# A change to a kernel

A Trainium2 kernel in raw Bass. Each change is traced through the code before it is run; then its result is given, and at the end why.

## The inputs

From the reference program:

~~~python
D_MODEL = 1024
BATCH = 1
SEQ = 256
DEPTH = 1
CONV_WIDTH = 512
CONV_KERNEL = 31
N_HEADS = 8
QK_NOPE_DIM = 64
QK_ROPE_DIM = 32
V_HEAD_DIM = 64
Q_LORA_RANK = 384
KV_LORA_RANK = 256
ROPE_THETA = 10000.0
Q_BLOCK = 128
QK_HEAD_DIM = QK_NOPE_DIM + QK_ROPE_DIM
MLA_WIDTH = N_HEADS * V_HEAD_DIM
D_FF = 2816
FFN_KERNEL = 3
N_BRANCHES = 2
NORM_EPS = 1e-6
IN_SPLITS = (2 * CONV_WIDTH, Q_LORA_RANK, KV_LORA_RANK, QK_ROPE_DIM, N_BRANCHES * D_MODEL)
D_IN = 2 * CONV_WIDTH + Q_LORA_RANK + KV_LORA_RANK + QK_ROPE_DIM + N_BRANCHES * D_MODEL
DEPTH_2 = 2
CHUNK = 64
RMS_EPS = 1e-6
POOL_WINDOWS = (2, 4, 8, 16)
N_POOL_GROUPS = len(POOL_WINDOWS)
POOL_WIDTH = D_MODEL // 2
POOL_GROUP = POOL_WIDTH // N_POOL_GROUPS
CONV_CH = D_MODEL // 2
CONV_K = 3
MIX_IN0 = POOL_WIDTH + 3 * CONV_CH
HEAD_DIM = 64
N_Q_HEADS = D_MODEL // HEAD_DIM
N_KV_HEADS = 2
Q_PER_KV = N_Q_HEADS // N_KV_HEADS
WINDOW = 128
WINDOW_CHUNKS = -(-WINDOW // CHUNK)
N_BUCKETS = 32
MAX_DISTANCE = 128
def setup_inputs(seed=0):
    out = dict(first_inputs(seed))
    for name, value in second_inputs(seed + 1).items():
        if name != "x":
            out[name + "_2"] = value
    return out
def setup_inputs(seed=0):
    import zlib
    import numpy as np
    out = dict(_drawn_inputs(seed))
    spreads = {}
    factors = {'conv_ln_b': 2.702,
     'q_norm_g': 8.0,
     'kv_norm_g': 3.246,
     'ev_norm_ffn_2': 3.09,
     'od_norm_mix_2': 3.952,
     'od_sinks_2': 64.0,
     'od_b_o_2': 10.242,
     'od_norm_ffn_2': 2.67,
     'final_norm_2': 23.222,
     'od_b_qkv_2': 3.76}
    for name, (base, spread) in spreads.items():
        noise = np.random.default_rng([zlib.crc32(name.encode()), seed]).standard_normal(out[name].shape)
        drawn = base * np.exp(spread * noise) if base else spread * noise
        out[name] = __import__('jax').numpy.asarray(drawn.astype(out[name].dtype))
    for name, factor in factors.items():
        out[name] = (out[name] * factor).astype(out[name].dtype)
    return out
~~~

## The kernel

This version passes the check below. Parts that the changes do not touch are left out, as marked.

~~~python
import concourse.bass as bass
from concourse import mybir
from contextlib import ExitStack
import numpy as np
P = 128
T = 256
D = 1024
KD = D // P
CW = 512
TAPS = 31
PADC = TAPS // 2
QR, KVR = 384, 256
# ... lines 13 to 23 left out
EPS = 1e-6
SCALE1 = float(96) ** -0.5
SCALE2 = float(64) ** -0.5
class Plan:
# ... lines 28 to 31 left out
        self.at = {}
# ... lines 33 to 36 left out
    def put(self, width, matrix, row, cols):
        if self.used + width > GW:
            self.fresh()
        off = self.used
        self.fill[-1].append((off, width, matrix, row, cols))
        self.used += width
# ... lines 43 to 47 left out
def spread(first, count, before=0, after=0):
    return [-1] * before + list(range(first, first + count)) + [-1] * after
def make_plan():
    p = Plan()
    at = p.at
# ... lines 53 to 58 left out
    rope0 = kv0 + KVR
# ... lines 60 to 63 left out
    for i in range(KVR // P):
# ... lines 65 to 77 left out
    for k in range(KVR // P):
        p.put(512, "w_ukv", k * P, values)
    at["v1"] = len(p.jobs)
    for t in range(2):
        p.jobs.append([(g, k * 512, k) for k in range(KVR // P)])
    head_jobs = {}
    def heads(a, b):
        p.fresh()
        for h in range(a, b):
# ... lines 87 to 89 left out
            p.tile("w_ukv", KVR // P, spread(h * P, 64, 0, 64))
# ... lines 91 to 102 left out
        at[name] = len(p.jobs)
        for i in range(ntiles):
            p.tile(matrix, ktiles, spread(i * P, P), whole)
    linear("mla_out", "w_mla_out", 4, KD)
# ... lines 107 to 131 left out
    for kv in range(2):
        p.tile("od_w_qkv_2", KD, spread(1024 + kv * 64, 64) * 2)
# ... lines 134 to 142 left out
AT = PLAN.at
# ... lines 144 to 146 left out
WHOLE = [0] + list(range(PLAN.jobs[AT["v1"]][0][0], PLAN.jobs[AT["mla_out"]][0][0]))
# ... lines 148 to 204 left out
SQ = {"x": 0, "q": 8, "kv": 11, "ln": 13, "h2": 17, "f": 25, "h4": 33, "od": 41}
STAT_OF = {SQ["h2"]: 1, SQ["f"]: 6, SQ["h4"]: 7, SQ["od"]: 8}
# ... lines 207 to 213 left out
def program(nc, wall, x_d, params_d, consts_d, pos_d, onehot_d, relb_d, poolw_d, recip_d, fgain_d,
# ... lines 215 to 217 left out
    MUL, ADD, SUB, MAX = ALU.mult, ALU.add, ALU.subtract, ALU.max
    ctx = ExitStack()
    with ctx:
        top = [(nc.sbuf_base + 63) // 64 * 64]
        def place(name, shape, dt, at=None):
# ... lines 223 to 241 left out
        rlat = place("rlat", [P, T], f32)
        rsq = place("rsq", [P, T], f32)
        ssum = place("ssum", [P, T], f32)
        var = place("var", [P, T], f32)
        par = place("par", [P, NPARAM], f32)
        con = place("con", [P, NCONST], f32)
        ones = place("ones", [P, P], f32)
# ... lines 249 to 349 left out
        bank = [psum[:, i, :] for i in range(8)]
        ident = con[:, CC["ident"]:CC["ident"] + P]
        before = con[:, CC["before"]:CC["before"] + P]
# ... lines 353 to 364 left out
        sq_done, stat_done, stat_read = sem("sq_done"), sem("stat_done"), sem("stat_read")
# ... lines 366 to 372 left out
        xg1_done, values_zeroed = sem("xg1_done"), sem("values_zeroed")
# ... lines 374 to 382 left out
        ang_ready, rope_sin, rope_ready = sem("ang_ready"), sem("rope_sin"), sem("rope_ready")
        ang_step = sem("ang_step")
# ... lines 385 to 470 left out
        def _(pool):
            pool.memset(ones[:], 1.0).then_inc(ones_set, 1)
            steps = [0]
            def add(dst, a, b, done):
                nc.gpsimd.tensor_tensor(dst, a, b, ADD).then_inc(done, 1)
            def sum_squares(first):
                for c in range(1, KD):
                    pool.wait_ge(sq_done, first + c + 1)
                    if c == 1:
                        if steps[0]:
                            pool.wait_ge(stat_done, STAT_OF[first])
                        add(ssum[:], sq[:, 0, :], sq[:, 1, :], pool_step)
                    else:
                        pool.wait_ge(pool_step, steps[0])
                        add(ssum[:], ssum[:], sq[:, c, :], summed if c == KD - 1 else pool_step)
                    steps[0] += c < KD - 1
            sum_squares(SQ["x"])
            turned_by = [0]
            def angle(ins):
                ins.then_inc(ang_step, 1)
                turned_by[0] += 1
                pool.wait_ge(ang_step, turned_by[0])
            po = nc.gpsimd
            a0, a1, a2 = ang[:, 0, :], ang[:, 1, :], ang[:, 2, :]
            pool.wait_ge(con_loaded, 32)
            angle(po.tensor_copy(a0, posi[:]))
            angle(po.tensor_scalar(a0, a0, con[:, CC["inv_freq"]:CC["inv_freq"] + 1], None, MUL))
            MAGIC = 12582912.0
            angle(po.tensor_scalar(a1, a0, float(1 / (2 * np.pi)), MAGIC, MUL, ADD))
            angle(po.tensor_scalar(a1, a1, MAGIC, None, SUB))
            two_pi = 2 * np.pi
            c1 = 6.28125
            c2 = float(np.float32(round((two_pi - c1) * 2 ** 22) / 2 ** 22))
            c3 = float(np.float32(two_pi - c1 - c2))
            for part in (c1, c2, c3):
                angle(po.tensor_scalar(a2, a1, -part, None, MUL))
                angle(po.tensor_tensor(a0, a2, a0, ADD))
            PI = 3.1415925
            angle(po.tensor_scalar(a1, a0, PI, -PI, ALU.min, MAX))
            po.tensor_scalar(a2, a1, 0.0, None, MAX)
            angle(po.tensor_scalar(a0, a1, 0.0, None, ALU.min))
            angle(po.tensor_tensor(a2, a2, a0, SUB))
            po.tensor_scalar(a2, a2, -1.0, float(np.pi / 2), MUL, ADD).then_inc(ang_ready, 1)
            pool.wait_ge(rope_sin, 2)
            pool.memset(tq[0:64, :], 1.0)
            angle(po.tensor_copy(cosb[:], ropet[:, 1, :]))
            angle(po.tensor_scalar(sinb[:], ropet[:, 0, :], con[:, CC["sign"]:CC["sign"] + 1], None, MUL))
            po.tensor_copy(tq[64:96, :], cosb[64:96, :])
            po.tensor_copy(tq[96:128, :], sinb[96:128, :]).then_inc(rope_ready, 1)
            pool.wait_ge(stat_done, 3)
            pool.memset(vpad1[:], 0.0).then_inc(values_zeroed, 1)
            pool.wait_ge(m_sum, KD)
            pool.dma_start(onehot[:], onehot_d).then_inc(table_loaded, 16)
            pool.dma_start(relb[:], relb_d).then_inc(table_loaded, 16)
            sum_squares(SQ["h2"])
            pool.memset(zeros[:], 0.0).then_inc(zeros_set, 1)
            pool.wait_ge(zeros_set, 1)
            pool.dma_start(rows_in[P:, :].rearrange("(b p) d -> p b d", p=P),
                           zeros[:].rearrange("p (a d) -> p a d", a=1).broadcast_to([P, 2 * NE + 1, D])
                           ).then_inc(rows_zeroed, 16)
            pool.dma_start(rows_out[(NE + 1) * P:, :].rearrange("(b p) d -> p b d", p=P),
                           zeros[:].rearrange("p (a d) -> p a d", a=1).broadcast_to([P, NE, D])
                           ).then_inc(rows_zeroed, 16)
            for i in range(2 * NF):
                pool.wait_ge(f_side, i + 1)
                add(facc[:, i // 2 % 2, i % 2, :], facc[:, i // 2 % 2, i % 2, :], fside[:, i // 2 % 2, i % 2, :], f_pool)
            pool.wait_ge(f_pool, 2 * NF)
            pool.wait_ge(rows_zeroed, 32)
            pool.dma_start(recip[:], recip_d).then_inc(late, 16)
            pool.dma_start(poolw[:], poolw_d).then_inc(late, 16)
            pool.wait_ge(table_out, 1)
            pool.dma_start(scratch.rearrange("q h r -> h q r"),
                           ttab[:].rearrange("h (a r) -> h a r", a=1).broadcast_to([NH2, P, 384])
                           ).then_inc(table_rep, 16)
            for c in range(KD):
                pool.wait_ge(sq2_done, c + 1)
                if c:
                    pool.wait_ge(sq_done, SQ["f"] + c + 1)
                    if c == 1:
                        pool.wait_ge(stat_done, STAT_OF[SQ["f"]])
                    else:
                        pool.wait_ge(pool_step, steps[0])
                    add(ssum[:], sq[:, 0, :] if c == 1 else ssum[:], sq[:, c, :], summed if c == KD - 1 else pool_step)
                    steps[0] += c < KD - 1
                if c == 0:
                    nc.gpsimd.tensor_copy(rlat[:], sq2[:, 0, :]).then_inc(summed2, 1)
                else:
                    pool.wait_ge(summed2, c)
                    add(rlat[:], rlat[:], sq2[:, c % 2, :], summed2)
# ... lines 560 to 571 left out
            for q in range(4):
                i = 3 - q
                pool.wait_ge(u_copied, q + 1)
                src, dst = pu[:, i, :], pa
                for step in range(i + 1):
                    sh = 1 << step
                    window(nc.gpsimd.tensor_tensor(dst[:, 16:PP], src[:, 16:PP], src[:, 16 - sh:PP - sh], ADD))
                    src, dst = dst, (pb_ if dst is pa else pa)
                window(nc.gpsimd.tensor_tensor(dst[:, 16:PP], src[:, 16:PP], recip[:, i, :], MUL))
                nc.gpsimd.tensor_tensor(pooled[:, i, :], dst[:, 16:PP], pu[:, i, 16:PP], SUB).then_inc(pooled_done, 1)
                pool.wait_ge(pooled_done, q + 1)
            for name in ("h4", "od"):
                sum_squares(SQ[name])
# ... lines 585 to 588 left out
            for first_head in (0, NH2 // 2):
                for part, first, cols, src in ((low, 0, slice(128, 320), 127), (high, 64, slice(192, KX), 127 + 64),
                                               (low, 0, slice(0, 64), 255), (high, 64, slice(0, 128), 255)):
                    width = cols.stop - cols.start
                    pool.dma_start(btab[part, first_head:first_head + NH2 // 2, cols],
                                   bass.AP(scratch.tensor, first * skew + src + first_head * 384,
                                           [[skew, 64], [384, NH2 // 2], [1, width]])
# ... lines 596 to 611 left out
            for t in range(2):
                for r, dst in enumerate((yrow1, yrow2)):
                    i = 2 * t + r
                    pool.indirect_dma_start(out=dst[:, t, :], out_offset=None, in_=rows_out,
# ... lines 616 to 618 left out
        def _(pe):
            stat = [0]
# ... lines 621 to 629 left out
            def piece(i, xh, xl, ready=None, moving=None):
# ... lines 631 to 634 left out
                for g, off, k in tiles:
                    once(lo_done, TURN[g] + 1)
                    if ready is not None:
                        once(*ready(k))
# ... lines 639 to 652 left out
            def job(n, xh, xl, ready=None, moving=None):
                while at_piece[0] < len(PIECES) and PIECES[at_piece[0]][0] == n:
                    piece(at_piece[0], xh, xl, ready, moving)
                    at_piece[0] += 1
            def whole_job(n, x, ready):
                if n >= 4:
                    wait_drained(pe, n - 4)
                for g, off, k in PLAN.jobs[n]:
                    once(w_loaded[g % NW], 16 * (g // NW + 1))
                    once(*ready(k))
                    mm = nc.tensor.matmul(jb(n), wraw[:, g % NW, off:off + P], x[:, k, :], start=(k == 0),
                                          stop=(k == PLAN.jobs[n][-1][2]))
                mm.then_inc(jobs_done, 1)
                at_piece[0] += 1
            def whole_values(t):
                n = AT["v1"] + t
                wait_drained(pe, n - 4)
                for g, off, k in PLAN.jobs[n]:
                    once(w_loaded[g % NW], 16 * (g // NW + 1))
                    once(lat_normed, 3 + k + 1)
                    mm = nc.tensor.matmul(bank[n % 4][:, :], lat[:, 3 + k, t * P:(t + 1) * P],
                                          wraw[:, g % NW, off:off + 512], start=(k == 0), stop=(k == 1))
                mm.then_inc(jobs_done, 1)
                at_piece[0] += 1
            def job_pair(n, xh, xl, ready):
                for last in (False, True):
                    for m in (n, n + 1):
                        if not last:
                            wait_drained(pe, m - 4)
                        for g, off, k in PLAN.jobs[m][KD - 1:] if last else PLAN.jobs[m][:KD - 1]:
                            once(lo_done, TURN[g] + 1)
                            once(*ready(k))
                            s = TURN[g] % NS
                            mm = three(jb(m), whi[:, s, off:off + P], wlo[:, s, off:off + P], xh[:, k, :], xl[:, k, :],
                                       k == 0, k == KD - 1)
# ... lines 688 to 699 stand in the diff
                sums([sq[:, c, :] for c in range(n)], lambda c: (sq_done, first + c + 1))
            def summed_squares(count):
                sums([ssum[:]], lambda c: (summed, count))
            pe.wait_ge(ones_set, 1)
            first = lambda k: (h_lo, k + 1)
            for n in range(2):
                whole_job(n, xg1, lambda k: (xg1_done, k + 1))
            summed_squares(1)
            for n in range(2, AT["latent"] + 5):
                job(n, ah, al, first)
            pe.wait_ge(con_loaded, 32)
            for n in range(5, 7):
                job(AT["latent"] + n, ah, al)
# ... lines 713 to 719 stand in the diff
                whole_values(t)
            def project(h):
                whole_job(HJ[h], lat, lambda k: (lat_normed, k + 1))
                whole_job(HJ[h] + 1, lat[:, 3:5, :], lambda k: (lat_normed, 3 + k + 1))
            def scores(h):
                wait_drained(pe, HJ[h] + 1)
                if h >= 2:
                    pe.wait_ge(exp_done, 2 * h - 2)
                for t in range(2):
                    mm = nc.tensor.matmul(bank[4 + 3 * (h % 2)][:, t * T:(t + 1) * T], qhd[:, h % 3, t * P:(t + 1) * P],
                                          khd[:, h % 3, :], start=True, stop=True)
                mm.then_inc(s_done, 1)
            def flip(h):
                pe.wait_ge(prob_done, 2 * h + 2)
                if h:
                    pe.wait_ge(pt_done, h)
                for kt in range(2):
                    for t in range(2):
                        mm = nc.tensor.transpose(bank[5][:, kt * T + t * P:kt * T + (t + 1) * P],
                                                 prob[:, h % 2, t, kt * P:(kt + 1) * P], ident)
                mm.then_inc(tr_done, 1)
            def weigh(p):
                pe.wait_ge(pt_done, 2 * p + 2)
                if p:
                    pe.wait_ge(o_lo, p)
                for a in range(2):
                    for kt in range(2):
                        mm = nc.tensor.matmul(bank[6][:, 0:T], vpad1[:, kt, (2 * p + a) * P:(2 * p + a + 1) * P],
                                              probT[:, a, kt, :], start=(a == 0 and kt == 0), stop=(a == 1 and kt == 1))
                mm.then_inc(pv_done, 1)
            def gate(j):
                whole_job(GJ[j], xg1, lambda k: (xg1_done, k + 1))
            for h in range(0, 3):
                project(h)
            scores(0); gate(5); scores(1); gate(6); flip(0); scores(2)
# ... lines 755 to 760 left out
            sums([acc[:, c, :] for c in range(4)], lambda c: (conv_step, 4 * TAPS))
            gate(13)
            squares(4, SQ["ln"])
            gate(14)
            gate(15)
            for i in range(KD):
                job(AT["mla_out"] + i, oh, ol, lambda k: (o_lo, k + 1))
# ... lines 768 to 780 left out
            pe.wait_ge(stat_read, stat[0])
            pe.wait_ge(summed, 3)
            nc.tensor.matmul(bank[7][:, 0:T], ones[:], ssum[:], start=True, stop=True)
            pe.wait_ge(summed2, KD)
            nc.tensor.matmul(bank[7][:, T:2 * T], ones[:], rlat[:], start=True, stop=True).then_inc(stat_done, 1)
            stat[0] += 1
# ... lines 787 to 789 left out
            def pool_mix(q):
                i = 3 - q
                pe.wait_ge(pooled_done, q + 1)
                if q == 3:
                    pe.wait_ge(stat_read, stat[0])
# ... lines 795 to 934 left out
            nc.tensor.matmul(count[:, 8:16], ones[:], selm[:, 0, :], start=False, stop=True)
            nc.tensor.matmul(count[:, 16:24], ones[:], selm[:, 0, :], start=True, stop=False)
            nc.tensor.matmul(count[:, 16:24], ones[:], selm[:, 1, :], start=False, stop=True).then_inc(slot_mm, 1)
# ... lines 938 to 1012 left out
        def _(act):
# ... lines 1014 to 1023 left out
            def split_to(g):
                while g_at[0] < GS and SPLITS[g_at[0]] <= g + 2:
                    split_hi()
            stats = [0]
            def std():
# ... lines 1029 to 1031 left out
                sc.activation(var[:], var[:], ACT.Sqrt).then_inc(std_done, 1)
            def operand_chunk(c, gain):
                sc.activation(ah[:, c, :], xres[:, c, :], ACT.Copy, scale=gain).then_inc(h_hi, 1)
                sc.activation(sq[:, c, :], xres[:, c, :], ACT.Square).then_inc(sq_done, 1)
            def last_granule(n):
                return PLAN.jobs[n][-1][0]
            def split_past(n):
                split_to(last_granule(n) + (RELEASE[last_granule(n)] == ("job", n + 1)))
# ... lines 1040 to 1043 left out
            split_to(-1)
# ... lines 1045 to 1053 left out
            for c in range(5):
# ... lines 1055 to 1057 left out
                sc.activation(sq[:, c, :], lat[:, c, :], ACT.Square).then_inc(sq_done, 1)
            split_to(last_granule(AT["latent"] + 6))
            std()
            split_to(last_granule(GJ[0]))
# ... lines 1062 to 1070 left out
                    if h >= 2:
                        act.wait_ge(tr_done, h - 1)
                    sc.activation(prob[:, h % 2, t, :], bank[4 + 3 * (h % 2)][:, t * T:(t + 1) * T], ACT.Exp,
                                  bias=st[:, h % 2, 2 + t:3 + t], scale=SCALE1, accum_out=st[:, h % 2, 4 + t:5 + t]
                                  ).then_inc(exp_done, 1)
            def turned(h):
                act.wait_ge(tr_done, h + 1)
                if h >= 2:
                    act.wait_ge(pv_done, h // 2)
                sc.activation(probT[:, h % 2, :, :].rearrange("p a b -> p (a b)"), bank[5][:, :], ACT.Copy
                              ).then_inc(pt_done, 1)
            def weighed(p):
                act.wait_ge(pv_done, p + 1)
                sc.activation(oh[:, p, :], bank[6][:, 0:T], ACT.Copy).then_inc(o_hi, 1)
            for j in range(5):
                gate(j)
            for t in range(2):
                n = AT["v1"] + t
                wait_job(act, n)
                act.wait_ge(values_zeroed, 1)
                src = bank[n % 4].rearrange("p (h c) -> p h c", h=4)
                dst = vpad1[:, t, :].rearrange("p (h c) -> p h c", h=4)
                sc.activation(dst[:, :, 0:64], src[:, :, 0:64], ACT.Copy)
                sc.activation(dst[:, :, 192:256], src[:, :, 64:128], ACT.Copy).then_inc(drained[n % 4], 1)
            softmax(0); softmax(1); turned(0); softmax(2); turned(1); softmax(3)
            weighed(0); turned(2); softmax(4); turned(3); softmax(5)
            weighed(1); turned(4); softmax(6); turned(5); softmax(7)
            weighed(2); turned(6); turned(7); weighed(3)
            first_mla = PLAN.jobs[AT["mla_out"]][0][0]
            split_to(first_mla - 2)
            for c in range(4):
                act.wait_ge(xc_done, c + 1)
                if c == 0:
                    act.wait_ge(pv_done, 4)
                sc.activation(sq[:, c, :], acc[:, c, :], ACT.Square).then_inc(sq_done, 1)
            split_to(first_mla - 1)
# ... lines 1107 to 1112 stand in the diff
                              scale=pcol("conv_ln_g", c)).then_inc(ln_silu, 1)
            wait_job(act, GJ[15])
            for c in range(4):
                act.wait_ge(ln_silu, c + 1)
# ... lines 1117 to 1123 stand in the diff
                act.wait_ge(m_sum, i + 1)
                sc.activation(mh[:, i, :], gates[:, i, :], ACT.Copy).then_inc(m_hi, 1)
            residual = [0]
            def take(phase, gain, second=None):
                for i in range(KD):
                    if i < KD - 1:
                        split_past(AT[phase] + i)
                    else:
                        split_to(last_granule(AT[phase] + i))
                    residual[0] += 1
                    act.wait_ge(x_new, residual[0])
                    operand_chunk(i, gain(i))
                    if second is not None:
                        if i >= 2:
                            act.wait_ge(summed2, i - 1)
                        sc.activation(sq2[:, i % 2, :], xres[:, i, :], ACT.Square, scale=pcol(second, i)).then_inc(sq2_done, 1)
                split_past(AT[phase] + KD - 1)
            take("w_out", lambda c: pcol("norm2_g", c))
            std()
            act.wait_ge(pads_set, 1)
            for i in range(NF + 2):
                if i < NF:
                    n = AT["up1"] + 2 * i
                    split_past(n + 1)
                    for a in range(2):
                        wait_drained(act, n + a)
                        if i >= 2:
                            act.wait_ge(f_prod, i - 1)
                        sc.activation(facc[:, i % 2, a, :], fpad[:, i % 2, a, 1:T + 1], ACT.Identity,
                                      scale=pcol("ffn_dw_w", (NF * 2) + a * NF + i),
                                      bias=pcol("ffn_dw_b", a * NF + i)).then_inc(f_tap, 1)
                        sc.activation(fside[:, i % 2, a, :], fpad[:, i % 2, a, 0:T], ACT.Copy,
                                      scale=pcol("ffn_dw_w", a * NF + i)).then_inc(f_side, 1)
                if 1 <= i <= NF:
                    act.wait_ge(f_acc, 2 * i - 1)
# ... lines 1159 to 1168 left out
            sc.activation(var[:], var[:], ACT.Sqrt).then_inc(rstd_sqrt, 1)
            for i in range(4):
                split_to(last_granule(AT["mix"] + 2 * i))
# ... lines 1172 to 1176 left out
            for q in range(4):
                split_to(last_granule(AT["mix"] + 8 + 2 * q))
# ... lines 1179 to 1198 left out
            sc.activation(rlat[:, 0:1], ident[:, 0:1], ACT.Exp)
            act.wait_ge(keys_zeroed, 1)
            for kv in range(2):
                n = AT["k2"] + kv
                split_past(n)
                wait_drained(act, n)
                for a in range(2):
                    h = slice(64 * a, 64 * a + 64)
                    sc.activation(k2[h, 2 * kv + a, :], kk[h, kv, :], ACT.Identity,
                                  bias=par[h, COL["bk"] + kv:COL["bk"] + kv + 1]).then_inc(key_biased, 1)
# ... lines 1209 to 1248 left out
            for i in range(KD):
                split_to(last_granule(AT["w_o"] + i))
# ... lines 1251 to 1326 left out
            act.wait_ge(flag_ready, 1)
            over = act.value_load(flag[0:1, 0:1])
            with act.If(over > 0):
                with act.Fori(NE, 2 * NE) as E:
                    expert(E)
                results(2 * NE)
            with act.Else():
                results(NE)
            for t in range(2):
                act.wait_ge(added, 2 * t + 2)
                sc.activation(junk[:] if t == 0 else outb[:, 1, :], xtm[:, t, :], ACT.Square,
                              accum_out=rs[:, 8 + t:9 + t]).then_inc(fin_sq, 1)
            act.wait_ge(fin_var, 1)
            sc.activation(rs[:, 12:14], rs[:, 10:12], ACT.Sqrt).then_inc(fin_std, 1)
        @block.vector
        def _(v):
            ve = nc.vector
            g_at = [0]
            chain = [0]
            stats = [0]
            stats_read = [0]
            def link(ins):
                ins.then_inc(vstep, 1)
                chain[0] += 1
                v.wait_ge(vstep, chain[0])
            def lo(dst, value, hi):
                return ve.tensor_tensor(dst, value, hi.bitcast(f32), SUB)
            def split_next():
                i = g_at[0]
                g_at[0] += 1
                v.wait_ge(hi_done, i + 1)
                lo(wlo[:, i % NS, :], wraw[:, SPLITS[i] % NW, :], whi[:, i % NS, :]).then_inc(lo_done, 1)
            def split_to(g):
                while g_at[0] < GS and SPLITS[g_at[0]] <= g + 2:
                    split_next()
            def last_granule(n):
# ... lines 1363 to 1374 stand in the diff
                link(ve.reciprocal(dst[:], var[:]))
            def normalise(n, dst, src, gain, first, scale, done):
                for c in range(n):
                    ve.scalar_tensor_tensor(dst(c), src(c), pcol(gain, first + c), scale[:], MUL, MUL).then_inc(done, 1)
            low_chunks = [0]
            def operand_low(c, gain):
                low_chunks[0] += 1
                v.wait_ge(h_hi, low_chunks[0])
                ve.scalar_tensor_tensor(al[:, c, :], xres[:, c, :], gain(c), ah[:, c, :].bitcast(f32), MUL, SUB
                                        ).then_inc(h_lo, 1)
            def lows(n, dst, value, hi, ready, done):
                for c in range(n):
                    v.wait_ge(ready[0], ready[1] + c + 1)
                    lo(dst[:, c, :], value(c), hi[:, c, :]).then_inc(done, 1)
            v.wait_ge(x_loaded, 16)
            v.wait_ge(par_loaded, 16)
            for c in range(KD):
                ve.tensor_scalar(xg1[:, c, :], xres[:, c, :], pcol("norm1_g", c), None, MUL).then_inc(xg1_done, 1)
            for c in range(KD):
                operand_low(c, lambda c: pcol("norm1_g", c))
            link(ve.tensor_tensor(gfg[:], par[:, COL["norm_f_g"]:COL["norm_f_g"] + KD],
                                  par[:, COL["ev_norm_mix_2"]:COL["ev_norm_mix_2"] + KD], MUL))
            link(ve.memset(u[:], 0.0))
            link(ve.tensor_scalar(nsk[:], par[:, COL["sinks"]:COL["sinks"] + NH2], -1.0, None, MUL))
            link(ve.tensor_tensor(rgain[:], par[:, COL["router"]:COL["router"] + KD * NE].rearrange("p (k e) -> p k e", k=KD),
                                  par[:, COL["od_norm_ffn_2"]:COL["od_norm_ffn_2"] + KD].rearrange("p (k a) -> p k a", a=1)
                                  .broadcast_to([P, KD, NE]), MUL))
            split_to(-1)
            inverse_std(D, rstd)
            conv_at = [0]
            def conv(count):
                for _ in range(count):
                    m = conv_at[0]
                    if m >= 4 * TAPS:
                        return
                    conv_at[0] += 1
                    pair, rest = divmod(m, 2 * TAPS)
                    tap, c = rest // 2, 2 * pair + rest % 2
                    if tap == 0:
                        v.wait_ge(glu_done, c + 1)
                        ve.tensor_scalar(acc[:, c, :], u[:, c, 0:T], pcol("conv_dw_w", c), pcol("conv_dw_b", c),
                                         MUL, ADD).then_inc(conv_step, 1)
                    else:
                        v.wait_ge(conv_step, m - 1)
                        ve.scalar_tensor_tensor(acc[:, c, :], u[:, c, tap:tap + T], pcol("conv_dw_w", 4 * tap + c),
                                                acc[:, c, :], MUL, ADD).then_inc(conv_step, 1)
            def drain(n, dst, scale=None):
                wait_job(v, n)
                ve.tensor_tensor(dst, jb(n), (rstd if scale is None else scale)[:], MUL).then_inc(drained[n % 4], 1)
            for i in range(4):
                split_to(i)
                drain(2 * i, u[:, i, PADC:PADC + T])
                drain(2 * i + 1, gsig[:, i, :])
                v.wait_ge(gate_sig, i + 1)
# ... lines 1429 to 1435 stand in the diff
                drain(n, lat[:, c, :])
                split_past(n)
                conv(2)
            v.wait_ge(rope_ready, 1)
            link(ve.tensor_tensor(cosb[:], cosb[:], rstd[:], MUL))
            link(ve.tensor_tensor(sinb[:], sinb[:], rstd[:], MUL))
            wait_job(v, AT["latent"] + 5)
            link(ve.tensor_tensor(kr[:], jb(AT["latent"] + 5), cosb[:], MUL))
            v.sem_inc(drained[(AT["latent"] + 5) % 4], 1)
            wait_job(v, AT["latent"] + 6)
            link(ve.tensor_tensor(sinb[:], jb(AT["latent"] + 6), sinb[:], MUL))
            v.sem_inc(drained[(AT["latent"] + 6) % 4], 1)
            link(ve.tensor_tensor(kr[:], kr[:], sinb[:], ADD))
            split_to(last_granule(AT["latent"] + 6))
            inverse_std(QR, rlat)
            normalise(3, lambda c: lat[:, c, :], lambda c: lat[:, c, :], "q_norm_g", 0, rlat, lat_normed)
            split_to(last_granule(GJ[0]))
            def gate(j):
                split_to(last_granule(GJ[j]))
                drain(GJ[j], gates[:, j, :])
                conv(3)
                split_past(GJ[j])
            def head_in(h):
                wait_job(v, HJ[h])
                if h >= 3:
                    v.wait_ge(s_done, h - 2)
                ve.tensor_tensor(qhd[:, h % 3, :], jb(HJ[h]), tq[:], MUL).then_inc(drained[HJ[h] % 4], 1)
                wait_job(v, HJ[h] + 1)
                ve.tensor_tensor(khd[:, h % 3, :], jb(HJ[h] + 1), kr[:], ADD).then_inc(drained[(HJ[h] + 1) % 4], 1)
            def maxima(h):
                v.wait_ge(s_done, h + 1)
                s_ = st[:, h % 2, :]
                ve.tensor_reduce(s_[:, 0:2], bank[4 + 3 * (h % 2)].rearrange("p (t k) -> p t k", t=2), AX.X, MAX
                                 ).then_inc(max_done, 1)
                v.wait_ge(max_done, h + 1)
                ve.tensor_scalar(s_[:, 2:4], s_[:, 0:2], -SCALE1, None, MUL).then_inc(neg_done, 1)
            def probabilities(h):
                v.wait_ge(exp_done, 2 * h + 2)
                s_ = st[:, h % 2, :]
                link(ve.reciprocal(s_[:, 8:10], s_[:, 4:6]))
                for t in range(2):
                    ve.tensor_scalar(prob[:, h % 2, t, :], prob[:, h % 2, t, :], s_[:, 8 + t:9 + t], None, MUL
                                     ).then_inc(prob_done, 1)
            def weighed(p):
# ... lines 1480 to 1486 stand in the diff
            def plain_gate(j):
                drain(GJ[j], gates[:, j, :])
            conv(8)
            for h in range(3):
                head_in(h); conv(3)
            maxima(0); conv(3); probabilities(0); conv(3); plain_gate(5)
            maxima(1); conv(3); probabilities(1); conv(3); plain_gate(6)
            maxima(2); conv(2); head_in(3); probabilities(2); conv(1); head_in(4); conv(2)
            maxima(3); conv(2); head_in(5); probabilities(3); conv(2); weighed(0); conv(5); plain_gate(7)
            conv(2); maxima(4); conv(3); probabilities(4); conv(3); plain_gate(8)
            conv(1); maxima(5); conv(2); head_in(6); probabilities(5); conv(2); weighed(1); conv(1); head_in(7)
            conv(2); maxima(6); conv(3); probabilities(6); conv(3); plain_gate(9)
            conv(1); maxima(7); conv(3); probabilities(7); conv(3); plain_gate(10)
            conv(2); weighed(2); conv(7); plain_gate(11)
            conv(4 * TAPS); plain_gate(12); weighed(3)
            stats_read[0] += 1
            v.wait_ge(stat_done, stats_read[0])
            for c in range(4):
                ve.scalar_tensor_tensor(acc[:, c, :], bank[7][:, 0:T], -1.0 / CW, acc[:, c, :], MUL, ADD
                                        ).then_inc(xc_done, 1)
            v.wait_ge(xc_done, 4)
            v.sem_inc(stat_read, 1)
            first_mla = PLAN.jobs[AT["mla_out"]][0][0]
            split_to(first_mla - 2)
            plain_gate(13)
            inverse_std(CW, rlat)
            for c in range(4):
                v.wait_ge(sq_done, SQ["ln"] + c + 1)
                ve.tensor_tensor(acc[:, c, :], acc[:, c, :], rlat[:], MUL).then_inc(xn_done, 1)
            split_to(first_mla - 1)
# ... lines 1517 to 1532 stand in the diff
                                        ).then_inc(drained[n % 4], 1)
                wait_drained(v, n)
                wait_drained(v, AT["mla_out"] + i)
                ve.tensor_tensor(gates[:, i, :], gates[:, i, :], gates[:, 8 + i, :], ADD).then_inc(m_sum, 1)
                if i:
                    v.wait_ge(m_hi, i)
                    lo(ml[:, i - 1, :], gates[:, i - 1, :], mh[:, i - 1, :]).then_inc(m_lo, 1)
            v.wait_ge(m_hi, KD)
            lo(ml[:, KD - 1, :], gates[:, KD - 1, :], mh[:, KD - 1, :]).then_inc(m_lo, 1)
            def residual(phase, gain=None, bias=None, ahead=None):
                for i in range(KD):
                    n = AT[phase] + i
                    split_to(last_granule(n))
                    if ahead is not None:
                        v.wait_ge(norm_done, i + 1)
                    wait_job(v, n)
                    if bias is None:
                        ve.tensor_tensor(xres[:, i, :], jb(n), xres[:, i, :], ADD).then_inc(x_new, 1)
                    else:
                        ve.scalar_tensor_tensor(xres[:, i, :], jb(n), pcol(bias, i), xres[:, i, :], ADD, ADD
                                                ).then_inc(x_new, 1)
                    if i and gain is not None:
                        operand_low(i - 1, gain)
                    if ahead is not None and i % 2 == 0 and i + 2 < KD:
                        ahead(i // 2 + 1)
                    if i < KD - 1:
                        split_past(n)
                if gain is not None:
                    operand_low(KD - 1, gain)
                split_past(AT[phase] + KD - 1)
            residual("w_out", lambda c: pcol("norm2_g", c))
            link(ve.memset(fpad[:], 0.0))
            v.sem_inc(pads_set, 1)
            inverse_std(D, rstd)
            def ffn_low(i, base):
                v.wait_ge(f_hi, base + i + 1)
                lo(fl[:, i, :], fprod[:, i % 2, :], fh[:, i, :]).then_inc(f_lo, 1)
            for i in range(NF + 3):
# ... lines 1571 to 1576 left out
                if i < NF:
                    n = AT["up1"] + 2 * i
                    split_to(last_granule(n))
                    for a in range(2):
                        drain(n + a, fpad[:, i % 2, a, 1:T + 1])
                if 1 <= i <= NF:
                    for a in range(2):
                        v.wait_ge(f_pool, 2 * i - 1 + a)
                        ve.scalar_tensor_tensor(facc[:, (i - 1) % 2, a, :], fpad[:, (i - 1) % 2, a, 2:2 + T],
                                                pcol("ffn_dw_w", 4 * NF + a * NF + i - 1), facc[:, (i - 1) % 2, a, :],
                                                MUL, ADD).then_inc(f_acc, 1)
# ... lines 1588 to 1592 left out
            split_to(last_granule(AT["mix"]))
            stats_read[0] += 1
            v.wait_ge(stat_done, stats_read[0])
            link(ve.tensor_scalar(var[:], bank[7][:, 0:T], EPS / D, EPS * EPS, MUL, ADD))
            link(ve.scalar_tensor_tensor(rsq[:], bank[7][:, T:2 * T], 1.0 / D, var[:], MUL, ADD))
            ve.reciprocal(rsq[:], rsq[:]).then_inc(rsq_done, 1)
            v.wait_ge(rsq_done, 1)
            def normalise_two(i):
                for c in (2 * i, 2 * i + 1):
                    ve.scalar_tensor_tensor(xres[:, c, :], xres[:, c, :], pcol("norm_f_g", c), rlat[:], MUL, MUL
                                            ).then_inc(norm_done, 1)
            def mid_norm():
                ve.tensor_scalar(var[:], bank[7][:, 0:T], 1.0 / D, EPS, MUL, ADD).then_inc(var2_done, 1)
                v.wait_ge(var2_done, 1)
                v.sem_inc(stat_read, 1)
            def mixer_conv(i):
# ... lines 1609 to 1612 left out
                for tap in (1, 2):
                    link(ve.scalar_tensor_tensor(zc[:, i, :], z[:, i, tap:tap + T], pcol("ev_conv_w_2", 4 * tap + i),
                                                 zc[:, i, :], MUL, ADD))
# ... lines 1616 to 1618 left out
            for i in range(4):
# ... lines 1620 to 1622 left out
                split_to(last_granule(n))
# ... lines 1624 to 1637 left out
            for q in range(4):
# ... lines 1639 to 1648 left out
                split_to(last_granule(n))
# ... lines 1650 to 1655 left out
                if q == 1:
                    v.wait_ge(rstd_sqrt, 2)
                    link(ve.reciprocal(rlat[:], var[:]))
# ... lines 1659 to 1663 left out
            inverse_std(D, rstd)
            for i in range(NF):
                n = AT["up2"] + 2 * i
                split_to(last_granule(n))
# ... lines 1668 to 1680 left out
            inverse_std(D, rstd)
            for i in range(3):
                n = AT["k2"] + i
                split_to(last_granule(n))
# ... lines 1685 to 1691 left out
            def values():
                v.wait_ge(keys_zeroed, 2)
                v.wait_ge(values_turned, 1)
                for a in range(2):
                    dst = v2[:, :, :].rearrange("p t (kv c) -> p t kv c", kv=2)[:, :, :, 192 * a:192 * a + 64]
                    ve.tensor_copy(dst, bank[7][:, 0:T].rearrange("p (t kv j) -> p t kv j", t=2, kv=2))
            def before_exp(p):
# ... lines 1699 to 1702 left out
                ve.scalar_tensor_tensor(s2[:, p % 2, :, :], psum[:, 4:6, 0:KX], SCALE2, btab[:, 2 * p:2 * p + 2, :], MUL, ADD
# ... lines 1704 to 1713 left out
                ve.tensor_tensor(s_[:, 12:16].rearrange("p (a t) -> p a t", a=2), sinks, neg, ADD).then_inc(neg_done, 1)
            def after_exp(p):
                s_ = st[:, p % 2, :]
                v.wait_ge(exp_done, 2 * NH1 + 5 * p + 5)
                link(ve.tensor_tensor(s_[:, 8:12], s_[:, 8:12], s_[:, 12:16], ADD))
# ... lines 1719 to 1766 left out
            for i in range(KD):
                n = AT["w_o"] + i
                split_to(last_granule(n))
                wait_job(v, n)
                ve.scalar_tensor_tensor(xres[:, i, :], jb(n), pcol("od_b_o_2", i), xres[:, i, :], ADD, ADD
# ... lines 1772 to 1784 left out
            link(ve.tensor_tensor(cmp1[:], cmp1[:], cmp2[:], ADD))
            link(ve.tensor_reduce(rank[:], cmp1[:], AX.X, ADD))
# ... lines 1787 to 1789 left out
            link(ve.tensor_tensor(rs[:, 12:14], rs[:, 8:10], rs[:, 10:12], ADD))
            ve.tensor_scalar(rs[:, 12:14], rs[:, 12:14], 1.0 / D, EPS, MUL, ADD).then_inc(tok_var, 1)
# ... lines 1792 to 1794 left out
            link(ve.tensor_tensor(row[:], counts, first_row.rearrange("p (t e) -> p t e", t=2), ADD))
            link(ve.tensor_tensor(row[:], row[:], spill[:], ADD))
            link(ve.tensor_tensor(row[:], row[:], selm[:], MUL))
            ve.tensor_reduce(rsum[:], row[:], AX.X, ADD)
# ... lines 1799 to 1823 left out
            link(ve.tensor_reduce(rs[:, 4:6], ex[:], AX.X, ADD))
            link(ve.reciprocal(rs[:, 6:8], rs[:, 4:6]))
            link(ve.tensor_tensor(comb[:], ex[:], rs[:, 6:8].rearrange("p (t a) -> p t a", a=1).broadcast_to([P, 2, NE]), MUL))
            for r in range(2):
                link(ve.tensor_tensor(ex[:], row[:], rr[:, :, r:r + 1].broadcast_to([P, 2, NE]), ALU.is_equal))
                link(ve.tensor_tensor(ex[:], ex[:], comb[:], MUL))
                link(ve.tensor_reduce(wrow[:, 2 * r:2 * r + 2], ex[:], AX.X, ADD))
# ... lines 1831 to 1869 left out
            for t in range(2):
                for r, src in enumerate((yrow1, yrow2)):
# ... lines 1872 to 1874 left out
                    ve.scalar_tensor_tensor(xtm[:, t, :], src[:, t, :], wrow[:, 2 * r + t:2 * r + t + 1], xtm[:, t, :],
                                            MUL, ADD).then_inc(added, 1)
            v.wait_ge(fin_sq, 2)
            ve.tensor_scalar(rs[:, 10:12], rs[:, 8:10], 1.0 / D, EPS, MUL, ADD).then_inc(fin_var, 1)
# ... lines 1879 to 1885 left out
def pack_weights(w):
    wall = np.zeros((GD + NE * BODY + 2, P, GW), np.float32)
    for g, fill in enumerate(PLAN.fill):
        for off, width, name, row, cols in fill:
# ... lines 1890 to 1907 left out
def pack_params(a):
    bqkv = a["od_b_qkv_2"][0]
    bk = np.stack([bqkv[1024 + kv * 64:1088 + kv * 64] for kv in (0, 0, 1, 1)])
# ... lines 1911 to 1969 left out
~~~

## The check

Each version is built for the chip and then run in the instruction-level simulator with its race detector on. The run must end, and the outputs must be finite and agree with the reference within bounds. A version can fail by a data race, a semaphore race, a deadlock, NaN or inf, wrong values, a read of memory that it has not written, or a refusal by the build. The simulator fills memory that was never written with NaN and refuses most reads of bytes that still belong to an earlier tile. The race detector takes semaphore waits and drains, with what follows from them, as order. Queue order serves between TensorE's matmuls and transposes, except in the row-tile case below; on another engine it does not order a compute instruction's write after an earlier compute instruction's read, whatever the distance. It also counts as data races, when nothing orders them, two engines on one PSUM bank and 32-partition quadrant, reads included; two matmuls from different row tiles of one tiling mode into one bank and quadrant; and two Pool instructions in which different Q7 cores both read or both write the same 16 partitions, the cores being counted from each operand's start partition. A wait on an engine's compute instruction covers its earlier compute instructions. Most reads of SBUF or PSUM bytes last written under another tensor's name are refused, padding included.

## Change 1, to the kernel above

~~~diff
--- before.py
+++ after.py
@@ -688,12 +688,12 @@
                         if last:
                             mm.then_inc(jobs_done, 1)
                 at_piece[0] += 2
-            def sums(chunks, ready):
-                if stat[0]:
+            def sums(chunks, ready, b=7):
+                if stat[0] and b == 7:
                     pe.wait_ge(stat_read, stat[0])
                 for c, chunk in enumerate(chunks):
                     pe.wait_ge(*ready(c))
-                    mm = nc.tensor.matmul(bank[7][:, 0:T], ones[:], chunk, start=(c == 0), stop=(c == len(chunks) - 1))
+                    mm = nc.tensor.matmul(bank[b][:, 0:T], ones[:], chunk, start=(c == 0), stop=(c == len(chunks) - 1))
                 mm.then_inc(stat_done, 1)
                 stat[0] += 1
             def squares(n, first):
@@ -713,7 +713,7 @@
             squares(3, SQ["q"])
             job(GJ[0], ah, al)
             squares_kv = [sq[:, 3 + c, :] for c in range(2)]
-            sums(squares_kv, lambda c: (sq_done, SQ["kv"] + c + 1))
+            sums(squares_kv, lambda c: (sq_done, SQ["kv"] + c + 1), 6)
             for j in range(1, 5):
                 job(GJ[j], ah, al)
             for t in range(2):
@@ -1107,6 +1107,7 @@
             std()
             for j in range(5, 13):
                 gate(j)
+            split_to(last_granule(AT["mla_out"]))
             for c in range(4):
                 act.wait_ge(xn_done, c + 1)
                 sc.activation(acc[:, c, :], acc[:, c, :], ACT.Silu, bias=pcol("conv_ln_b", c),
@@ -1117,7 +1118,6 @@
                 sc.activation(lnh[:, c, :], acc[:, c, :], ACT.Copy).then_inc(ln_hi, 1)
             for j in range(13, 16):
                 gate(j)
-            split_to(last_granule(AT["mla_out"]))
             split_to(last_granule(AT["mla_out"] + 4))
             for i in range(KD):
                 split_to(last_granule(AT["conv_out"] + i))
@@ -1363,12 +1363,12 @@
                 return PLAN.jobs[n][-1][0]
             def split_past(n):
                 split_to(last_granule(n) + (RELEASE[last_granule(n)] == ("job", n + 1)))
-            def inverse_std(width, dst):
+            def inverse_std(width, dst, b=7):
                 s = stats[0]
                 stats[0] += 1
                 stats_read[0] += 1
                 v.wait_ge(stat_done, stats_read[0])
-                link(ve.tensor_scalar(var[:], bank[7][:, 0:T], 1.0 / width, EPS, MUL, ADD))
+                link(ve.tensor_scalar(var[:], bank[b][:, 0:T], 1.0 / width, EPS, MUL, ADD))
                 v.sem_inc(var_done, 1)
                 v.sem_inc(stat_read, 1)
                 v.wait_ge(std_done, s + 1)
@@ -1429,7 +1429,7 @@
                 wait_drained(v, 2 * i)
                 ve.tensor_tensor(u[:, i, PADC:PADC + T], u[:, i, PADC:PADC + T], gsig[:, i, :], MUL).then_inc(glu_done, 1)
                 split_past(2 * i + 1)
-                conv(5 if i == 1 else 8 if i > 1 else 0)
+                conv((0, 5, 8, 5)[i])
             for c in range(5):
                 n = AT["latent"] + c
                 split_to(last_granule(n))
@@ -1480,7 +1480,7 @@
                 v.wait_ge(o_hi, p + 1)
                 lo(ol[:, p, :], bank[6][:, 0:T], oh[:, p, :]).then_inc(o_lo, 1)
             gate(0)
-            inverse_std(KVR, rlat)
+            inverse_std(KVR, rlat, 6)
             normalise(2, lambda c: lat[:, 3 + c, :], lambda c: lat[:, 3 + c, :], "kv_norm_g", 0, rlat, lat_normed)
             for j in range(1, 5):
                 gate(j)
@@ -1517,16 +1517,17 @@
             plain_gate(14)
             plain_gate(15)
             lows(4, lnl, lambda c: acc[:, c, :], lnh, (ln_hi, 0), ln_lo)
-            split_to(last_granule(AT["mla_out"]))
             for i in range(KD):
                 n = AT["mla_out"] + i
-                split_to(last_granule(n))
+                if i % 4 == 1:
+                    split_to(last_granule(n))
                 wait_job(v, n)
                 v.wait_ge(gates_sig, 8 + i + 1)
                 ve.tensor_tensor(gates[:, 8 + i, :], jb(n), gates[:, 8 + i, :], MUL).then_inc(drained[n % 4], 1)
             for i in range(KD):
                 n = AT["conv_out"] + i
-                split_to(last_granule(n))
+                if i % 4 == 1:
+                    split_to(last_granule(n))
                 wait_job(v, n)
                 v.wait_ge(gates_sig, i + 1)
                 ve.scalar_tensor_tensor(gates[:, i, :], jb(n), pcol("b_conv_out", i), gates[:, i, :], ADD, MUL
~~~

### Trace

1. The hunks in order.
- PE `sums`: new parameter `b`. The wait on `stat_read` is kept only for `b == 7`, and the matmul writes `bank[b][:, 0:T]`.
- PE kv call: `sums(squares_kv, ..., 6)` writes bank 6 and drops `pe.wait_ge(stat_read, 2)`.
- ACT: `split_to(last_granule(AT["mla_out"]))` moves from after `gate(15)` to before the Silu loop. It touches `whi`, `hi_done`.
- DVE `inverse_std`: reads `bank[b]`.
- DVE: the `conv` count at i = 3 falls from 8 to 5.
- DVE: `inverse_std(KVR, rlat, 6)`.
- DVE: one `split_to` is removed, and the splits in the `mla_out` and `conv_out` loops run only at i = 1 and 5. These touch `wlo`, `lo_done`.

2. Statistic numbering. `summed_squares(1)` raises `stat_done` to 1, `squares(3, SQ["q"])` to 2, the kv sum to 3. The conv mean gives 4, `ln` 5 and `h2` 6, which agrees with `STAT_OF[SQ["f"]] = 6`. `stat[0] += 1` and `v.sem_inc(stat_read, 1)` still run for b = 6, so all counts are unchanged. The conv-mean sum waits `stat_read >= 3`, which covers the DVE reads of bank 7 (q) and bank 6 (kv).

3. Is bank 6 free and legal? The output is `[128, 256]` fp32, 1 KiB, with `start=(c == 0)`. Jobs use `n % 4`, and `scores` uses banks 4 and 7, `flip` bank 5. The next printed user of bank 6 is `weigh(0)`, behind `pe.wait_ge(pt_done, 2)`. PE reaches it after `whole_values`, whose `once(lat_normed, 3 + k + 1)` waits for 4 and 5. Those increments come from the kv `normalise`, which follows the linked read of bank 6. That wait orders the reuse. The reverse order, DVE read after PE write, is `v.wait_ge(stat_done, 3)`.

4. What else did the dropped wait order? `stat_read >= 2` said that DVE had passed its own `v.wait_ge(stat_done, 2)` and read the q sums. Now the third increment of `stat_done` is held only by `sq_done >= 12, 13` and by the waits inside `job(GJ[0], ah, al)`. Question: is the increment 2→3 ordered after DVE's `wait_ge(stat_done, 2)`?
- `sq_done` 12 and 13 come from ACT squares of `lat[:, 3:5]`, drained by DVE before `inverse_std(QR, rlat)`. They give no such order.
- GJ[0] is `latent + 7` if jobs are consecutive, so its bank wait is on the drain of `latent + 3`, also earlier.
- `once(lo_done, TURN[g] + 1)` for the granule of GJ[0]: DVE runs `split_to(last_granule(AT["latent"] + 6))` before `inverse_std`, with a lookahead of `g + 2`. That most likely already covers the GJ[0] granule, so no order comes from there either.

The increment can therefore land before DVE's wait for 2.

5. Does that make the wait one that different increments can meet? All increments of `stat_done` are attached to matmuls, `mm.then_inc(stat_done, 1)`. The Trainium skill, TensorE: Matmul & The Clock Gate, states that matmuls start and end in program order. Value 2 is thus always first reached by the q sum, and a waiter that sees 3 still has the q sum complete. The q sums stay intact in bank 7, since the next write there is `scores(1)`, behind the `lat_normed` waits of step 3. The wait has one possible satisfier, and nothing clears the semaphore in the printed lines.

6. Pool's `pool.wait_ge(stat_done, 3)` before `pool.memset(vpad1[:], 0.0)`. This wait implies that `vpad1` shares bytes with something finished by statistic 3. The direct meaning is the PE reads of `sq[:, 0:5, :]`, and those are still covered by the third increment. The old chain also carried PE ← `stat_read >= 2` ← DVE's write of `var` from bank 7, and everything before it on DVE: `kr`, `cosb`, `sinb`, the latent drains. If `vpad1` lay over `cosb` or `sinb`, that order would now rest on `lo_done` alone. The placement lines 249 to 349 are left out. Of the printed lines, ACT waits `pv_done >= 4` (the last read of `vpad1` by `weigh`) exactly before rewriting `sq[:, 0, :]`, which points to `vpad1` lying over `sq`: both hold 2048 fp32 per partition (8 × 256 and 2 × 1024). For `sq`, the third increment follows the last PE read and, through `sq_done >= 13`, the ACT writes, so the memset remains ordered.

7. `var` and `rlat`. The kv `tensor_scalar` into `var` stands in the same DVE position, after `v.wait_ge(std_done, 2)` and the linked reciprocal of the q statistic. Only its source bank differs.

8. `conv` count. Before the change 0+5+8+8 = 21 steps, now 18. The later `conv(4 * TAPS)` finishes whatever remains up to m = 124, before `plain_gate(12)`. Step m = 62 needs `glu_done >= 3` and m = 63 needs 4, long given. PE waits `conv_step >= 124` after the attention block, so nothing starves. The chain `conv_step >= m - 1` depends on m only.

9. The moved ACT split. It now follows `std()` for `ln` and gates 5 to 12, and precedes the wait on `xn_done`. It adds granules up to `last_granule(mla_out) + 2`, one more than `split_to(first_mla - 1)` if job 0 fits in `first_mla`: granule `first_mla + 2`. `mla_out` holds 8 jobs × 4 tiles; `mla_out + 4` as a split point suggests two granules, so `first_mla + 2` is the first `conv_out` granule. `split_hi` is left out (lines 1014 to 1023). Could it block on something behind the Silu loop? Its weight load may wait for release of a raw slot by gates up to 15. PE's `gate(14)` and `gate(15)` wait drains of jobs four back, done on DVE by `plain_gate`, none behind ACT's Silu. The `ah`-split gates 0 to 4, the earlier users of `whi` slots, finished long before. DVE produces `xn_done` without any `hi_done` beyond `first_mla`. No printed line forms a cycle.

10. The thinned DVE splits, with F = `first_mla`. `split_to(F - 1)` covers F and F+1, all of `mla_out`. At i = 1, `split_to(F)` covers F+2; PE job 0 is drained first, which only frees PE. At i = 5, `split_to(F + 1)` covers F+3, one trip later than before; jobs up to `mla_out + 3` are complete, and ACT's `split_to(last_granule(AT["mla_out"] + 4))` is unchanged. `conv_out` job 0 needs F+2, given. At i = 1 F+4 is split, at i = 5 F+5, ahead of `w_out`, whose `residual` calls `split_to` on every trip. Later splitting cannot overwrite a live slot: each `split_next` waits `hi_done >= i + 1` and the slot is `i % NS`. ACT's next hi splits may wait for `lo_done`, and it then waits `m_sum >= i + 1`; at i = 4 its granule F+5 could need lows no newer than F+4, done at DVE's i = 1.

11. Weighing. No certain fault follows from the printed lines. The possible ones are a lost transitive order for the `vpad1` memset, a detector objection to the `stat_done` increment, and a split cycle in unprinted code. The riskiest new access is the kv matmul into bank 6 with its DVE read, closed by `v.wait_ge(stat_done, stats_read[0])` and, against `weigh(0)`, by `once(lat_normed, 3 + k + 1)`. The forecast is a pass.

Verdict before the run: it passes the check (chance of passing: 77 in 100).

### Result

The version failed with a data race.

~~~text
RaceCondition: Serialization hazard (Pool instruction with Q7 core 0 writing SBUF partitions 64-79 then Pool instruction with Q7 core 4 writing SBUF partitions 64-79): the earlier instruction is Pool instruction #32 and engine Pool is only synchronized with Pool instructions through #31 when the current instruction issues; two Q7 cores both reading, or both writing, the same 16 SBUF partitions at the same time can corrupt data and hang the Pool engine (seen on trn2 hardware). Make the Pool engine wait for the earlier instruction's completion before it issues the current one.
Earlier instruction:
I-1317 :  PL TensorCopy wait:S[ang_step]>=15 out=[dt.float32@tq_77_set+16384:[[256, 32], [1, 256]]] in=[dt.float32@cosb_78_set+16384:[[256, 32], [1, 256]]] 
Current instruction:
I-1320 :  PL Memset wait:S[stat_done]>=3 out=[dt.float32@vpad1_56_set:[[2048, 128], [1, 2048]]] mode=Const constant=0  update:S[values_zeroed]++1
~~~

## Trying a fix

Instruction #32 copies `cosb[64:96, :]` to `tq[64:96, :]`. Cores count from the operand's start, so core 0 writes partitions 64-79. The `vpad1` memset starts at partition 0, so core 4 writes them. Its only wait is `stat_done` at 3; #32 ends under `rope_ready`, for which Pool never waits. Before the change, PE's third sum waited for `stat_read` at 2, which DVE raised after `v.wait_ge(rope_ready, 1)`. Passing 6 to `sums` dropped that wait. Step 6 saw this chain shorten, but weighed only shared bytes. The `tq[96:128, :]` copy has the same fault against cores 6 and 7. Pool needs that order back. Waiting for `rope_ready` would cover both copies; waiting for `stat_read` at 2 also restores DVE's earlier order without delaying PE.

~~~diff
--- before.py
+++ after.py
@@ -519,4 +519,5 @@
             po.tensor_copy(tq[96:128, :], sinb[96:128, :]).then_inc(rope_ready, 1)
             pool.wait_ge(stat_done, 3)
+            pool.wait_ge(stat_read, 2)
             pool.memset(vpad1[:], 0.0).then_inc(values_zeroed, 1)
             pool.wait_ge(m_sum, KD)
~~~

DVE's second `stat_read` increment follows its `rope_ready` wait, so Pool now knows both `tq` copies are complete. The third increment comes from DVE after the second, so the count is unambiguous. DVE reaches the second without `values_zeroed`, so the wait closes no cycle. No space changes. The remaining risk is a second fault hidden by the first, chiefly the thinned low splits or left-out users of bank 6. A pass is expected. Chance of passing: 84 in 100.

The patched version passed the check.

The pass confirms that order through DVE suffices for the check; the patched version was not run on a chip. The patch cures the fault but orders more than needed: the memset now also waits for DVE's read of the q sums. "without delaying PE" holds only for direct waits: ACT's drains of the value jobs wait for `values_zeroed`, and PE's later jobs need those drains.

## Why change 1 failed

The check and the message give the rule: two Pool instructions in which different Q7 cores both read or both write the same 16 partitions need order on the earlier one's completion between them, whatever the tensors. Before the change, `rope_ready` reached Pool through DVE, PE and `stat_done`.

This kernel was not run on a chip. The message reports corruption and hangs on trn2. The Trainium skill, GPSIMD Engine Reference, agrees that consecutive Pool instructions are no barrier between cores.

The trace in hindsight. Step 6 reached the right memset and the shortened chain, then closed with "so the memset remains ordered". It listed what the chain carried "on DVE: `kr`, `cosb`, `sinb`, the latent drains", but not `v.wait_ge(rope_ready, 1)`, printed just above the `cosb` and `sinb` products. No step looked at the memset's neighbours on Pool, copies that start at partitions 64 and 96. Step 4 had found no substitute order after DVE's wait for 2, but did not ask about the earlier `rope_ready` wait. DVE's `split_to(last_granule(AT["latent"] + 6))` follows that wait, and the message shows that `lo_done` gave no order there either.

The overlay of `vpad1` on `sq` in step 6 and the granule numbers in steps 9 and 10 were inferences. Step 11 listed the memset's lost order as possible, but called the bank 6 access the riskiest. That access, the `stat_done` increment and the suspected split cycle were not reported: the patched version keeps those lines and passed.

To carry over. When a change drops a semaphore wait, follow the lost chain back through every wait it passed on, including back to the engine that waits at its end. For a Pool instruction at that end, compare the start partition of each operand with those of Pool's earlier instructions. Where different Q7 cores would both read or both write the same 16 partitions, check that a wait, direct or through other engines, still covers the earlier instruction's completion, even when the tensors differ.
